# A change to a kernel

A Trainium2 kernel in raw Bass. Each change is traced through the code before it is run; then its result is given, and at the end why.

## The inputs

From the reference program:

~~~python
D_MODEL = 1024
BATCH = 1
SEQ = 256
DEPTH = 2
CHUNK = 64
Q_BLOCK = 128
ROPE_THETA = 10000.0
EPS = 1e-6
A_HEADS = 4
A_HEAD_DIM = 64
A_V_DIM = 2 * A_HEAD_DIM
B_HEADS = 8
B_KV_HEADS = 2
B_HEAD_DIM = 64
WINDOW = 128
WINDOW_CHUNKS = WINDOW // CHUNK
A_Q = A_HEADS * 2 * A_HEAD_DIM
A_K = A_HEADS * 2 * A_HEAD_DIM
A_V = A_HEADS * A_V_DIM
B_Q = B_HEADS * B_HEAD_DIM
B_K = B_KV_HEADS * B_HEAD_DIM
B_V = B_KV_HEADS * B_HEAD_DIM
L0_IN = A_Q + A_K + A_V + B_Q + B_K + B_V
L0_OUT = A_V + B_Q
L0_SPLIT = (A_Q, A_Q + A_K, A_Q + A_K + A_V, A_Q + A_K + A_V + B_Q,
            A_Q + A_K + A_V + B_Q + B_K)
C_HEADS = 16
C_Q_RANK = 256
C_KV_RANK = 128
C_NOPE = 64
C_ROPE = 32
C_V = 64
C_QK = C_NOPE + C_ROPE
C_IN = C_Q_RANK + C_KV_RANK + C_ROPE
C_OUT = C_HEADS * C_V
D_FF = 2816
N_EXPERTS = 8
TOP_K = 2
D_FF_EXPERT = 3584
kernel_name = "hybrid_diff_swa_mla_moe_trunk"
_drawn_inputs = setup_inputs
def setup_inputs(seed: int = 0) -> dict:
    key = jax.random.key(seed)
    ks = jax.random.split(key, 32)
    def w(k, shape, fan_in):
        return jax.random.normal(k, shape, jnp.float32) * fan_in ** -0.5
    def gain(k, n):
        return 1.0 + 0.05 * jax.random.normal(k, (n,), jnp.float32)
    return {
        "x": jax.random.normal(ks[0], (BATCH, SEQ, D_MODEL), jnp.float32),
        "l0_norm_attn": gain(ks[1], D_MODEL),
        "l0_w_in": w(ks[2], (D_MODEL, L0_IN), D_MODEL),
        "l0_a_q_norm": gain(ks[3], A_HEAD_DIM),
        "l0_a_k_norm": gain(ks[4], A_HEAD_DIM),
        "l0_a_lambda": 0.1 * jax.random.normal(ks[5], (4, A_HEAD_DIM), jnp.float32),
        "l0_a_subln": gain(ks[6], A_V_DIM),
        "l0_b_q_norm": gain(ks[7], B_HEAD_DIM),
        "l0_b_k_norm": gain(ks[8], B_HEAD_DIM),
        "l0_b_sinks": 0.5 * jax.random.normal(ks[9], (B_HEADS,), jnp.float32),
        "l0_w_out": w(ks[10], (L0_OUT, D_MODEL), L0_OUT),
        "l0_norm_ffn": gain(ks[11], D_MODEL),
        "l0_ffn_w_gu": w(ks[12], (D_MODEL, 2 * D_FF), D_MODEL),
        "l0_ffn_w_down": w(ks[13], (D_FF, D_MODEL), D_FF),
        "l1_norm_attn": gain(ks[14], D_MODEL),
        "l1_c_w_in": w(ks[15], (D_MODEL, C_IN), D_MODEL),
        "l1_c_q_lora_norm": gain(ks[16], C_Q_RANK),
        "l1_c_kv_lora_norm": gain(ks[17], C_KV_RANK),
        "l1_c_w_uq": w(ks[18], (C_Q_RANK, C_HEADS * C_QK), C_Q_RANK),
        "l1_c_w_ukv": w(ks[19], (C_KV_RANK, C_HEADS * (C_NOPE + C_V)), C_KV_RANK),
        "l1_c_q_norm": gain(ks[20], C_QK),
        "l1_c_k_norm": gain(ks[21], C_QK),
        "l1_c_w_out": w(ks[22], (C_OUT, D_MODEL), C_OUT),
        "l1_norm_ffn": gain(ks[23], D_MODEL),
        "l1_router": w(ks[24], (D_MODEL, N_EXPERTS), D_MODEL),
        "l1_exp_w_gu": w(ks[25], (N_EXPERTS, D_MODEL, 2 * D_FF_EXPERT), D_MODEL),
        "l1_exp_w_down": w(ks[26], (N_EXPERTS, D_FF_EXPERT, D_MODEL), D_FF_EXPERT),
    }
def setup_inputs(seed=0):
    import zlib
    import numpy as np
    out = dict(_drawn_inputs(seed))
    spreads = {}
    factors = {'l0_b_q_norm': 4.691,
     'l0_b_k_norm': 4.711,
     'l0_b_sinks': 8.0,
     'l1_c_q_lora_norm': 3.955,
     'l1_c_kv_lora_norm': 3.08,
     'l1_c_q_norm': 8.0,
     'l1_c_k_norm': 4.146}
    for name, (base, spread) in spreads.items():
        noise = np.random.default_rng([zlib.crc32(name.encode()), seed]).standard_normal(out[name].shape)
        drawn = base * np.exp(spread * noise) if base else spread * noise
        out[name] = __import__('jax').numpy.asarray(drawn.astype(out[name].dtype))
    for name, factor in factors.items():
        out[name] = (out[name] * factor).astype(out[name].dtype)
    return out
~~~

## The kernel

This version passes the check below. Parts that the changes do not touch are left out, as marked.

~~~python
import math
import numpy as np
import concourse.bass as bass
from concourse import mybir
from contextlib import ExitStack
P = 128
D = 1024
SEQ = 256
NT = SEQ // P
KC = D // P
CHUNK = 64
EPS = 1e-6
# ... lines 13 to 15 left out
ZB_Q, ZB_K, ZB_V = 1536, 2048, 2176
L0_IN = 2304
N_QK_A, N_QK_B = 16, 10
C_HEADS, C_NOPE, C_ROPE, C_V = 16, 64, 32, 64
C_QK = C_NOPE + C_ROPE
C_QR, C_KVR = 256, 128
# ... lines 22 to 26 left out
COLS = 512
RING = 6
SLOTS = 3
# ... lines 30 to 45 left out
UQ = dense_pieces("w_uq", C_QR, C_HEADS * C_QK)
UKV = [("w_ukv", 0, 0, 1, 2048)]
OUT1 = dense_pieces("w_out1", D, D)
def ffn_pieces():
# ... lines 50 to 52 left out
    for k, w in chunks:
        step = PIECE // w
        for kind in ("ffn_g", "ffn_u"):
            out += [(kind, k, c, c + step, w) for c in range(0, KC, step)]
# ... lines 57 to 83 left out
assert len(UQ) == SLOTS and NU % LOOP_HOMES == 0
# ... lines 85 to 104 left out
    return max(i0 for i0 in GATHERS if i0 <= i)
# ... lines 106 to 122 left out
STREAM = IN0 + OUT0 + FFN + IN1 + UKV + UQ + OUT1
FILL = (3, 3, 3, 3, 1)
# ... lines 125 to 136 left out
def first(pieces):
    return STREAM.index(pieces[0])
# ... lines 139 to 143 left out
X_LORA = X_NORM2 + 4
X_MERGE1 = X_LORA + 2
X_NORM3 = X_MERGE1 + 4
# ... lines 147 to 168 left out
def build(nc, A):
# ... lines 170 to 172 left out
    with ctx:
# ... lines 174 to 208 left out
        tabs = sb("tabs", [P, 1024])
        arena1 = sb("arena1", [P, 5120])
        arena2 = sb("arena2", [P, 8192])
        arena3 = sb("arena3", [P, 2560])
        z = arena1[:, 0:NT * L0_IN].rearrange("p (t n) -> p t n", t=NT)
        k1 = arena1[:, 0:NT * 1536].rearrange("p (t n) -> p t n", t=NT)
        v1 = arena1[:, 3072:3072 + NT * 1024].rearrange("p (t n) -> p t n", t=NT)
        triu = arena1[:, 0:P]
        iota = arena1[:, P:2 * P]
        ones = arena1[:, 2 * P:3 * P]
        tie = arena1[:, 384:448].rearrange("p (e f) -> p e f", e=NE)
        caps = arena1[:, 448:456]
        rank_at = arena1[:, 457:464]
        names = arena1[:, 465:472]
        fold = arena1[:, 472:480]
        rt = arena1[:, 512:1024]
        onehot_gated = arena1[:, 1024:1024 + NT * NE * CAP].rearrange("p (t e s) -> p t e s", t=NT, e=NE)
        aT_pair = arena1[:, 2560:3072].rearrange("p (j n) -> p j n", j=4)
        aT_third = arena1[:, 3072:3328].rearrange("p (j n) -> p j n", j=4)
        aT_last = tabs[:, 0:4 * CAP].rearrange("p (j n) -> p j n", j=4)
        tokens_in = arena1[:, 3328:3328 + KC * 2 * CAP]
# ... lines 230 to 240 left out
        packed_gated = arena1[:, 1024:1024 + NT * SLOT0[NE]].rearrange("p (t s) -> p t s", t=NT)
        scatT_blocks = arena2[:, 1536:3072].rearrange("p (b n) -> p b n", b=6)
        y_exp = arena2[:, 3840:4864]
        y_blocks = (y_exp, arena3[:, 0:1024])
        act_pair = arena2[:, 4864:5376]
        act_third = arena2[:, 5376:5888]
        act_last = arena2[:, 5888:6400]
        aux = arena2[:, 6400:7936].rearrange("p (g n) -> p g n", g=NG)
        gate = arena3[:, 1024:2560].rearrange("p (g n) -> p g n", g=NG)
        raw_gains = arena3[:, D:D + 4 * HD].rearrange("p (k d) -> p k d", k=4)
        raw_lam = arena3[:, D + 256:D + 512].rearrange("p (k d) -> p k d", k=4)
        raw_gains1 = arena3[:, D + 512:D + 704].rearrange("p (k d) -> p k d", k=2)
        sq = arena3[:, 0:1024]
        k_sq = arena3[:, 0:1024]
        q_sq = arena2[:, 2560:4096]
        probs = arena3[:, 0:2048].rearrange("p (b s m n) -> p b s m n", b=2, s=2, m=2)
        probsT = tabs[:, 0:1024].rearrange("p (b m n) -> p b m n", b=2, m=4)
        sig = arena3[:, 0:1024].rearrange("p (b n) -> p b n", b=2)
# ... lines 259 to 267 stand in the diff
        x_loaded = [sem(f"x_loaded{t}") for t in range(NT)]
        gains_loaded = sem("gains_loaded")
        idle_set = sem("idle_set")
        ident_loaded = sem("ident_loaded")
        early_loaded = sem("early_loaded")
        tab_in = sem("tab_in")
        lora_loaded = sem("lora_loaded")
        moe_loaded = sem("moe_loaded")
        ring_loaded = [sem(f"ring_loaded{i}") for i in range(RING)]
        hi_ready = sem("hi_ready")
        lo_ready = sem("lo_ready")
        used = sem("pieces_used")
        neg_half_set = sem("neg_half_set")
        tabs_built = sem("tabs_built")
        pool_step = sem("pool_step")
        dve_step = sem("dve_step")
# ... lines 284 to 300 left out
        qk_transposed = sem("qk_transposed")
        qkT_ready = sem("qkT_ready")
        scored = sem("scored")
        first_tile = sem("first_tile_done")
        qkT_copied = sem("qkT_copied")
# ... lines 306 to 314 left out
        probs_transposed = sem("probs_transposed")
        probsT_ready = sem("probsT_ready")
# ... lines 317 to 351 left out
        def per(value, e, step):
            return value if e is None else e * step + value
# ... lines 354 to 357 left out
        def _(sp):
            def load(u, src, n):
                if u >= RING:
                    sp.wait_ge(lo_ready, 2 * (u - RING + 1))
                sp.dma_start(ring[:, u % RING, 0:n], src).then_inc(ring_loaded[u % RING], 16)
# ... lines 363 to 366 left out
            for u, piece in enumerate(STREAM):
                n = piece_floats(piece)
                load(u, A["dense_tiles"][u, :, 0:n], n)
            def first_free(i):
                if i == 0:
                    sp.wait_ge(used, first(FFN) + len(FFN))
# ... lines 373 to 419 left out
        def _(pool):
# ... lines 421 to 425 left out
            for k, name in enumerate(("l0_a_q_norm", "l0_a_k_norm", "l0_b_q_norm", "l0_b_k_norm")):
# ... lines 427 to 429 left out
            pool.dma_start(arena3[:, D + 256:D + 512],
# ... lines 431 to 473 left out
            build_tables(lambda k: (tab1[:, k, :, 0:96], tab1[:, k, :, 96:128]), raw_gains1, 16, 64, 96)
# ... lines 475 to 478 left out
            for t in range(NT):
# ... lines 480 to 482 left out
                cos, sin = tab1[:, 1, t, C_NOPE:C_QK], tab1[:, 1, t, 96:128]
# ... lines 484 to 487 left out
                pool.tensor_scalar(k_rope[:, t, 64:65], k_rope[:, t, 64:65], C_QK * EPS, None, ALU.add)\
# ... lines 489 to 491 left out
            pool.wait_ge(qk_transposed, 24)
            pool.dma_start(triu, A["triu"]).then_inc(moe_loaded, 16)
            pool.dma_start(iota, A["iota"]).then_inc(moe_loaded, 16)
            pool.dma_start(arena1[:, 384:448], A["tie"]).then_inc(moe_loaded, 16)
            pool.dma_start(arena1[:, 448:480], A["order"]).then_inc(moe_loaded, 16)
# ... lines 497 to 505 left out
        def _(a):
# ... lines 507 to 511 left out
            def split_piece(u, n):
# ... lines 513 to 516 left out
                for half in halves:
                    for o0, o1, g in half:
                        hi, src = w_hi[:, u % SLOTS, o0:o1], ring[:, u % RING, o0:o1]
                        if g is None:
                            ins = a.activation(hi, src, ACT.Copy)
                        else:
                            ins = a.activation(hi, src, ACT.Copy, scale=gains[:, g:g + 1])
                    ins.then_inc(hi_ready, 3 - len(halves))
            def split_ahead(u):
                v = u + SLOTS
                if v < U0:
                    split_piece(v, piece_floats(STREAM[v]))
            def after(u, task=None):
                if task is not None:
                    a.wait_ge(used, u + 1)
                    task()
                split_ahead(u)
            def split_bank(i, dst, src):
                a.wait_ge(transposed, i + 1)
                a.activation(dst, src, ACT.Copy).then_inc(hi_split, 1)
            def split_half(i, t, g, b):
                split_bank(i, hT_hi[:, 4 * g:4 * g + 4, t * P:(t + 1) * P], bank(b).rearrange("p (c n) -> p c n", c=4))
# ... lines 539 to 545 stand in the diff
                    a.wait_ge(bias_ready, s0 // 2 + i + 1)
                    if i >= 2:
                        a.wait_ge(probs_transposed, s0 + 2 * i - 2)
                    sm = small[:, i % 2, :]
                    if kind == "AB" and j >= 2:
                        a.activation(sm[:, 16:20], sm[:, 12:16], ACT.Exp)
                    for s in range(2):
                        for m in range(2):
                            o, c = 2 * m + s, 4 * j + 2 * s + m
                            ins = a.activation(probs[:, i % 2, s, m, 0:nk],
                                               bank(6 * (i % 2) + m)[:, s * SEQ:s * SEQ + nk], ACT.Exp,
                                               bias=sm[:, 4 + o:5 + o], scale=q_scale[:, 0, t, c:c + 1],
                                               accum_out=sm[:, 8 + o:9 + o])
                        ins.then_inc(exp_done, 1)
                def copy_probs(j):
                    t, p = j // 8, j % 8
                    nb = (t + 1) * (1 if kind == "AB" and p < 4 else 2)
                    a.wait_ge(probs_transposed, s0 + j + 1)
                    if j >= 2:
                        a.wait_ge(pv_done, s0 + j - 1)
                    a.activation(probsT[:, j % 2, 0:nb, :],
                                 bank(2 + j % 2)[:, 0:nb * P].rearrange("p (b n) -> p b n", b=nb),
                                 ACT.Copy).then_inc(probsT_ready, 1)
                    if kind == "AB" and p == 5:
                        a.wait_ge(pv_done, s0 + 8 * t + 4)
                        for hd in range(A_HEADS):
                            c = R_OFF[R_SUB + t] + hd
                            ins = a.activation(h[:, t, hd * P:(hd + 1) * P], bank(4)[:, hd * P:(hd + 1) * P],
                                               ACT.Square, accum_out=stat[:, c:c + 1])
                        ins.then_inc(squared, 1)
                exps(0)
                exps(1)
# ... lines 578 to 583 stand in the diff
                        split_ahead(ahead[HI_AHEAD.index(j)])
                    if j == 4:
                        split_half(i0, 0, 0, 5)
                    if j == 5:
                        split_half(i0 + 1, 0, 1, 1)
                split_half(i0 + 2, 1, 0, 4)
                split_half(i0 + 3, 1, 1, 5)
            a.dma_start(ident[:, :], A["ident"]).then_inc(ident_loaded, 16)
            a.dma_start(gains[:, :], A["gains"]).then_inc(gains_loaded, 16)
            split_half(X_NORM0, 0, 0, 0)
            split_half(X_NORM0 + 1, 1, 0, 2)
            a.wait_ge(gains_loaded, 16)
            for u in range(3):
                split_piece(u, piece_floats(STREAM[u]))
# ... lines 598 to 605 left out
            for i, (_, n, c0, c1, w) in enumerate(IN0):
                def task():
                    q = IN0_ORDER.index(n)
                    for t in range(NT):
                        if q == 0:
                            a.wait_ge(rstd_ready, R_NORM0 + t + 1)
                        dst, src = z[:, t, n * COLS:n * COLS + w], bank((4 + 2 * q + t) % 8)[:, 0:w]
                        if n * COLS == ZB_Q:
                            dst = dst.rearrange("p (s m d) -> p m s d", s=4, m=2)
                            src = src.rearrange("p (m s d) -> p m s d", s=4, m=2)
                        evacuate(dst, src, stat[:, R_OFF[R_NORM0 + t]:R_OFF[R_NORM0 + t] + 1])
# ... lines 617 to 632 left out
            def copy_heads(i, dst, b):
                a.wait_ge(qk_transposed, i + 1)
                a.activation(dst, b, ACT.Copy).then_inc(qkT_ready, 1)
# ... lines 636 to 640 left out
            attention(0, "AB", range(len(IN0) - LATE, len(IN0)), X_MERGE0)
            for i in range(len(OUT0) - 2):
                after(first(OUT0) + i)
            f0 = first(FFN)
# ... lines 645 to 653 left out
            for i, (name, k, c0, c1, w) in enumerate(FFN):
# ... lines 655 to 685 left out
            for t in range(NT):
                if t == 0:
                    a.wait_ge(first_tile, F_IN1)
                else:
                    a.wait_ge(used, first(IN1) + len(IN1))
# ... lines 691 to 697 left out
                for c0, c1, acc in ((0, C_QR, stat[:, o:o + 1]), (C_QR, C_QR + C_KVR, stat[:, o + 1:o + 2]),
                                    (C_QR + C_KVR, C_IN, k_rope[:, t, 64:65])):
                    ins = a.activation(hflat[:, C_IN * t + c0:C_IN * t + c1], z1[:, t, c0:c1], ACT.Square,
                                       accum_out=acc)
                ins.then_inc(squared, 1)
                split_ahead(first(IN1) + t)
            for t in range(NT):
# ... lines 705 to 707 left out
                else:
                    a.wait_ge(used, first(UKV) + 1)
                kb = k1[:, t, :].rearrange("p (s n) -> p s n", n=C_QK)
                o = R_OFF[R_LORA + t]
                for n in range(4):
                    src = bank(4 * t + n).rearrange("p (s n) -> p s n", n=C_NOPE + C_V)
                    a.activation(kb[:, 4 * n:4 * n + 4, 0:C_NOPE], src[:, :, 0:C_NOPE], ACT.Copy,
# ... lines 715 to 720 left out
                if t == 0:
                    split_ahead(first(UKV))
            def query_copies(t):
# ... lines 724 to 726 left out
                else:
                    a.wait_ge(used, first(UQ) + len(UQ))
                o = R_OFF[R_LORA + t]
                for n in range(3):
                    a.activation(q1[t][:, n * COLS:(n + 1) * COLS], bank(4 * t + n), ACT.Copy,
                                 scale=stat[:, o:o + 1]).then_inc(q_evac, 1)
            def query_squares(t):
                a.wait_ge(q_evac, 3 * t + 3)
                if t:
                    a.wait_ge(ms_ready, R_KQ1 + NT + 1)
                a.activation(q_sq, q1[t], ACT.Square).then_inc(q_squared, 1)
            def last_values():
                vb = v1[:, 1, :].rearrange("p (s n) -> p s n", n=C_V)
                o = R_OFF[R_LORA + 1]
                for n in range(4):
                    src = bank(4 + n).rearrange("p (s n) -> p s n", n=C_NOPE + C_V)
                    ins = a.activation(vb[:, 4 * n:4 * n + 4, :], src[:, :, C_NOPE:], ACT.Copy,
                                       scale=stat[:, o + 1:o + 2])
# ... lines 745 to 765 stand in the diff
                a.wait_ge(transposed, X_NORM3 + 2 * g + 1)
                a.activation(x_cols[:, 4 * g:4 * g + 4, 0:P], bank(g).rearrange("p (c n) -> p c n", c=4), ACT.Copy)\
                    .then_inc(x_copied, 1)
                a.wait_ge(x_updated, 11 + g)
                norm_square(R_NORM3, g, h[:, g, :])
            for t in range(NT):
                o = R_OFF[R_NORM3 + t]
                a.wait_ge(rstd_ready, R_NORM3 + t + 1)
                a.activation(h[:, t, :], x[:, t, :], ACT.Copy, scale=stat[:, o:o + 1]).then_inc(h_ready, 1)
            a.wait_ge(router_step, 1)
            a.activation(rt[:, 0:16], rt[:, 16:32], ACT.Exp).then_inc(logit_exp, 1)
            def copy_tokens(i0):
                i0, i1 = GATHERS[i0]
                n, banks = SLOT0[i1] - SLOT0[i0], gather_banks(i0, i1)
                per_bank = KC // len(banks)
                xT = tokens_in[:, 0:KC * n].rearrange("p (c n) -> p c n", c=KC)
                for q, b in enumerate(banks):
                    a.wait_ge(gathered, gathered_through(i0) - len(banks) + q + 1)
# ... lines 784 to 795 left out
            def copy_scatters():
                for q, (b, blocks, n) in enumerate(((3, (0, 2), P), (4, (2, 4), P), (5, (4, 5), 96), (5, (5, 6), 64))):
# ... lines 798 to 872 left out
        def _(v):
# ... lines 874 to 878 left out
            def split_part(u, k):
                halves = piece_halves(u)
                v.wait_ge(hi_ready, 2 * u + (k + 1 if len(halves) == 2 else 2))
                for o0, o1, g in halves[k]:
                    lo, src = w_lo[:, u % SLOTS, o0:o1], ring[:, u % RING, o0:o1]
                    hi = w_hi[:, u % SLOTS, o0:o1].bitcast(f32)
                    if g is None:
                        ins = v.tensor_tensor(lo, src, hi, ALU.subtract)
                    else:
                        ins = v.scalar_tensor_tensor(out=lo, in0=src, scalar=gains[:, g:g + 1], in1=hi,
# ... lines 889 to 897 left out
            def after(u, task=None):
                if task is not None:
# ... lines 900 to 902 left out
            def split_bank(i, dst, hi, src):
                v.wait_ge(hi_split, i + 1)
                v.tensor_tensor(dst, src, hi.bitcast(f32), ALU.subtract).then_inc(lo_split, 1)
# ... lines 906 to 910 left out
                v.tensor_scalar(s, s, inv, EPS, ALU.mult, ALU.add).then_inc(ms_ready, 1)
            def norm_mean(r, nsq, t):
                v.wait_ge(squared, nsq + t + 1)
                mean_square(r + t, 1.0 / D)
            def rotate(zt, nh, width, lead, half, cos, sin):
                s = zt.rearrange("p (s n) -> p s n", n=width)
                tmp = rope_tmp[:, 0:nh * 2 * half].rearrange("p (s n) -> p s n", n=2 * half)
                link(v.tensor_tensor(tmp[:, :, 0:half], s[:, :, lead + half:lead + 2 * half],
                                     bc(sin[:, 0:half], 1, nh), ALU.mult))
                link(v.tensor_tensor(tmp[:, :, half:2 * half], s[:, :, lead:lead + half],
                                     bc(sin[:, half:2 * half], 1, nh), ALU.mult))
                link(v.tensor_tensor(s, s, bc(cos, 1, nh), ALU.mult))
                return v.tensor_tensor(s[:, :, lead:], s[:, :, lead:], tmp, ALU.add)
            def query_scale(t, c0, r, nh, scale):
# ... lines 925 to 931 stand in the diff
                    b = 6 * (i % 2)
                    sc = PS[:, b:b + 2, :].rearrange("p m (s n) -> p m s n", s=2)
                    fields = small[:, i % 2, :].rearrange("p (f m s) -> p f m s", m=2, s=2)
                    scale = q_scale[:, 1, t, 4 * j:4 * j + 4].rearrange("p (s m) -> p m s", s=2)
                    v.wait_ge(scored, s0 // 2 + i + 1)
                    ins = v.memset(sc[0:CHUNK, :, :, nk - CHUNK:nk], NEG)
                    if kind == "AB" and j >= 2:
                        if t == 1:
                            link(ins)
                            ins = v.memset(sc[CHUNK:P, :, :, 0:CHUNK], NEG)
                        link(ins)
                        link(v.tensor_reduce(fields[:, 0], sc[:, :, :, 0:nk], AX.X, ALU.max))
                        link(v.tensor_tensor(fields[:, 5], fields[:, 0], scale, ALU.mult))
                        link(v.tensor_tensor(fields[:, 1], fields[:, 5], sink_of(1, j), ALU.min))
# ... lines 946 to 953 left out
                def back(i):
# ... lines 955 to 958 left out
                    v.wait_ge(exp_done, s0 + 2 * i + 2)
                    if kind == "C":
# ... lines 961 to 976 left out
                    if kind == "AB" and j == 3:
                        v.wait_ge(squared, 11 + t)
                        mean_square(R_SUB + t, 1.0 / A_VD)
                def final(t, g):
                    v.wait_ge(pv_done, s0 + 8 * t + 4 * g + 4)
                    if kind == "AB" and g:
                        ins = v.tensor_tensor(h[:, t, 512:1024].rearrange("p (s n) -> p s n", n=HD),
                                              bank(5).rearrange("p (s n) -> p s n", n=HD),
                                              bc(rinv[:, t, 0:8], 2, HD), ALU.mult)
                    elif kind == "AB":
                        o = R_OFF[R_SUB + t]
                        v.wait_ge(rstd_ready, R_SUB + t + 1)
                        ha = h[:, t, 0:512].rearrange("p (s n) -> p s n", n=A_VD)
                        link(v.tensor_tensor(ha, bank(4).rearrange("p (s n) -> p s n", n=A_VD),
                                             bc(stat[:, o:o + 4], 2, A_VD), ALU.mult))
                        ins = v.tensor_tensor(ha, ha, bc(subln[:, :], 1, A_HEADS), ALU.mult)
                    else:
                        ins = v.tensor_tensor(h[:, t, g * 512:(g + 1) * 512].rearrange("p (s n) -> p s n", n=C_V),
                                              bank(4 + g).rearrange("p (s n) -> p s n", n=C_V),
                                              bc(rinv[:, t, 8 * g:8 * g + 8], 2, C_V), ALU.mult)
# ... lines 997 to 1002 stand in the diff
                        front(j + 2)
                    if j == 5:
                        split_half(i0, 0, 0, 5)
                    if j == 6:
                        split_half(i0 + 1, 0, 1, 1)
                    if j in LO_AHEAD:
                        split_ahead(ahead[LO_AHEAD.index(j)])
                    if j % 4 == (2 if kind == "C" else 3):
                        final(j // 4, 0)
                    if j % 4 == 3:
                        final(j // 4, 1)
                split_half(i0 + 2, 1, 0, 4)
                split_half(i0 + 3, 1, 1, 5)
                split_ahead(ahead[2])
# ... lines 1017 to 1019 left out
            def residual(pieces, k, between):
                u0 = first(pieces)
                v.wait_ge(early_out, 1 if pieces is OUT0 else 2)
# ... lines 1023 to 1025 left out
                between()
                v.wait_ge(first_tile, k)
                add_residual(0, 1, bank(1))
                v.wait_ge(used, u0 + len(pieces))
# ... lines 1030 to 1058 left out
            for i, (_, n, c0, c1, w) in enumerate(IN0):
# ... lines 1060 to 1089 left out
            def copy_heads(i, dst, b):
                v.wait_ge(qk_transposed, i + 1)
                v.tensor_copy(dst, b).then_inc(qkT_copied, 1)
# ... lines 1093 to 1100 left out
            attention(0, "AB", range(len(IN0) - LATE, len(IN0)), X_MERGE0)
            f0 = first(FFN)
# ... lines 1103 to 1120 left out
            for i, (name, k, c0, c1, w) in enumerate(FFN):
# ... lines 1122 to 1161 left out
            split_part(first(IN1) + 1, 0)
            add_ffn(0, 1)
            split_part(first(IN1) + 1, 1)
# ... lines 1165 to 1173 left out
            for t in range(NT):
# ... lines 1175 to 1181 left out
                split_ahead(first(IN1) + t)
            v.wait_ge(tabs_built, 2)
            half = C_ROPE // 2
            def key_sums(t):
# ... lines 1186 to 1190 left out
                v.tensor_scalar(s, s, k_rope[:, t, 64:65], 1.0 / C_QK, ALU.add, ALU.mult).then_inc(ms_ready, 1)
            def key_heads(t):
                r = R_KQ1 + t
                s = stat[:, R_OFF[r]:R_OFF[r] + C_HEADS]
                kb = k1[:, t, :].rearrange("p (s n) -> p s n", n=C_QK)
# ... lines 1196 to 1199 left out
            def values(t):
                vb = v1[:, t, :].rearrange("p (s n) -> p s n", n=C_V)
                o = R_OFF[R_LORA + t]
                for n in range(4):
                    src = bank(4 * t + n).rearrange("p (s n) -> p s n", n=C_NOPE + C_V)
                    v.wait_ge(k_ready, 4 * t + n + 1)
                    ins = v.tensor_scalar(vb[:, 4 * n:4 * n + 4, :], src[:, :, C_NOPE:], stat[:, o + 1:o + 2], None,
                                          ALU.mult)
                ins.then_inc(v_copied, 1)
            def query_sums(t):
                r = R_KQ1 + NT + t
                v.wait_ge(q_squared, t + 1)
                link(v.tensor_reduce(stat[:, R_OFF[r]:R_OFF[r] + C_HEADS],
                                     q_sq.rearrange("p (s n) -> p s n", n=C_QK), AX.X, ALU.add))
                mean_square(r, 1.0 / C_QK)
            def query_heads(t):
                rotated = rotate(q1[t], C_HEADS, C_QK, C_NOPE, half, tab1[:, 0, t, 0:96], tab1[:, 0, t, 96:128])
                return rotated.then_inc(qk_normed, 1)
            def transposed_heads(t, q):
                g = 3
                copy_heads(8 + 8 * q + 4 * t + g, (kT1, qT1)[q][0:C_QK, 4 * g:4 * g + 4, t * P:(t + 1) * P],
                           bank(4 * t + g)[0:C_QK, :].rearrange("p (s n) -> p s n", s=4))
            def query_scales(t):
                v.wait_ge(rstd_ready, R_KQ1 + NT + t + 1)
                query_scale(t, 0, R_KQ1 + NT + t, C_HEADS, C_QK ** -0.5)
            for t in range(NT):
                v.wait_ge(rstd_ready, R_LORA + t + 1)
                if t == 0:
                    values(t)
                key_sums(t)
                if t == 0:
                    split_ahead(first(UKV))
            key_heads(0)
            query_sums(0)
            key_heads(1)
            transposed_heads(0, 0)
            query_heads(0)
# ... lines 1237 to 1246 stand in the diff
                    .then_inc(x_copied_odd, 1)
            residual(OUT1, F_OUT1, lambda: copy_half(0))
            norm_mean(R_NORM3, 20, 0)
            copy_half(1)
            L = rt[:, 32:48]
            Lt = L.rearrange("p (t e) -> p t e", t=NT)
            norm_mean(R_NORM3, 20, 1)
            v.wait_ge(routed, 1)
            v.tensor_copy(logits_T, bank(4)[:, 0:SEQ]).then_inc(logits_out, 1)
            v.wait_ge(moe_loaded, 64)
            v.wait_ge(tabs_built, 3)
            v.wait_ge(folded, 1)
            v.wait_ge(rstd_ready, R_NORM3 + NT)
# ... lines 1260 to 1335 left out
            def pick(dst, src):
                link(v.tensor_tensor(picked, perm, bc(src, 1, M), ALU.mult))
# ... lines 1338 to 1435 left out
        def _(pe):
# ... lines 1437 to 1440 left out
            def keep_clock(b, n):
                for _ in range(n):
                    pe.matmul(bank(b), hT_hi[:, 0, 0:P], hT_hi[:, 0:2, :].rearrange("p c n -> p (c n)"),
                              start=True, stop=True)
# ... lines 1445 to 1447 left out
            def transpose_half(src, t, g, b):
                for c in range(4):
                    cc = 4 * g + c
                    ins = pe.transpose(bank(b)[:, c * P:(c + 1) * P], src[:, t, cc * P:(cc + 1) * P], ident[:, :])
# ... lines 1452 to 1454 left out
            def project(pieces, bank_of, ready):
                u0 = first(pieces)
                for i, (_, n, c0, c1, w) in enumerate(pieces):
                    for t in range(NT):
                        ready(i, n, c0, t)
                        ins = piece_products(u0 + i, t, bank_of(n, t)[:, 0:w])
                    ins.then_inc(used, 1)
            def piece_products(u, t, out):
                return chunk_products(u, t, out, STREAM[u][2], STREAM[u][3])
            def chunk_products(u, t, out, k0, k1):
                c0, w = STREAM[u][2], STREAM[u][4]
                s = u % SLOTS
                for c in range(k0, k1):
                    o = (c - c0) * w
                    piece_wait(u, o)
# ... lines 1470 to 1476 stand in the diff
                    nk = P * (t + 1)
                    if i >= 2:
                        pe.wait_ge(exp_done, s0 + 2 * i - 2)
                    for s in range(2):
                        p = 2 * (i % 4) + s
                        for m in range(2):
                            if kind == "AB":
                                r = slice(m * HD, (m + 1) * HD)
                                q = qkT0[r, p if p < 4 else 8 + p - 4, t * P:(t + 1) * P]
                                kk = qkT0[r, 4 + p if p < 4 else 12, 0:nk]
                            else:
                                q = qT1[0:C_QK, 2 * p + m, t * P:(t + 1) * P]
                                kk = kT1[0:C_QK, 2 * p + m, 0:nk]
                            ins = pe.matmul(bank(6 * (i % 2) + m)[:, s * SEQ:s * SEQ + nk], q, kk, start=True, stop=True)
                    ins.then_inc(scored, 1)
                def transposes(i):
                    t, p = i // 8, i % 8
                    maps = 1 if kind == "AB" and p < 4 else 2
                    if maps == 1:
                        pe.wait_ge(probs_ready, 4 * t + p + 1)
                    else:
                        pe.wait_ge(exp_done, s0 + i + 1)
                    if i >= 2:
                        pe.wait_ge(probsT_ready, s0 + i - 1)
# ... lines 1501 to 1506 left out
                def values(i):
                    t, p = i // 8, i % 8
                    pe.wait_ge(probsT_ready, s0 + i + 1)
# ... lines 1510 to 1513 left out
                    maps = 1 if kind == "AB" and p < 4 else 2
                    for m in range(maps):
                        if kind == "AB" and p < 4:
                            out = bank(4)[:, p * P:(p + 1) * P]
                            col, w = ZA_V + p * A_VD, A_VD
                        elif kind == "AB":
                            hd = p - 4 + 4 * m
                            out = bank(5)[:, hd * HD:(hd + 1) * HD]
                            col, w = ZB_V + m * HD, HD
                        else:
                            hd = 2 * p + m
                            out = bank(4 + hd // 8)[:, (hd % 8) * C_V:(hd % 8 + 1) * C_V]
                            col, w = hd * C_V, C_V
                        for b in range(t + 1):
                            vv = (z if kind == "AB" else v1)[:, b, col:col + w]
                            ins = pe.matmul(out, probsT[:, i % 2, m * (t + 1) + b, :], vv,
# ... lines 1530 to 1543 stand in the diff
                        pe.wait_ge(exp_done, s0 + 14)
                        transpose_half(h, 0, 1, 1)
                    if i == 7:
# ... lines 1547 to 1552 stand in the diff
                chunk_products(u0, 0, bank(0), 1, 2)
                for g in range(2):
                    pe.wait_ge(merged, m0 + 3 + g)
                    transpose_half(h, 1, g, 4 + g)
                chunk_products(u0, 0, bank(0), 2, 4)
                pe.wait_ge(lo_split, i0 + 2)
                chunk_products(u0 + 1, 0, bank(0), 4, 8).then_inc(early_out, 1)
            pe.wait_ge(idle_set, 1)
            idle_clock(7, 3)
            pe.wait_ge(ident_loaded, 16)
            for g in range(2):
                for t in range(NT):
                    if g == 0:
                        pe.wait_ge(x_loaded[t], 16)
                    transpose_half(x, t, g, 2 * t + g)
            def bank0(n, t):
# ... lines 1569 to 1575 left out
            project(IN0, bank0, ready0)
            pe.wait_ge(evacuated, 10)
            for t in range(NT):
                pe.wait_ge(qk_normed, 3 + t)
                for g in range(4):
                    for j in range(4 * g, min(4 * g + 4, 13)):
                        if j < 8:
                            src = z[:, t, j * P:(j + 1) * P]
                        else:
                            src = z[:, t, ZB_Q + (j - 8) * P:ZB_Q + (j - 7) * P]
                        ins = pe.transpose(bank(4 * t + g)[:, (j % 4) * P:(j % 4 + 1) * P], src, ident[:, :])
                    ins.then_inc(qk_transposed, 1)
            pe.wait_ge(qkT_ready, 4)
            pe.wait_ge(qkT_copied, 4)
            attention(0, "AB", OUT0, X_MERGE0)
            def first_halves(updated, banks):
                for t in range(NT):
                    pe.wait_ge(x_updated, updated + t)
                    transpose_half(x, t, 0, banks[t])
            def rest_of_out(pieces, i0, updated, banks):
                u0 = first(pieces)
# ... lines 1597 to 1601 left out
                first_halves(updated, banks)
# ... lines 1603 to 1605 left out
            f0 = first(FFN)
# ... lines 1607 to 1615 left out
            for i, (name, k, c0, c1, w) in enumerate(FFN):
# ... lines 1617 to 1663 left out
            u = first(IN1)
# ... lines 1665 to 1681 left out
            u = first(UKV)
# ... lines 1683 to 1692 left out
                    ins = product(bank(4 * t + n), hT_hi[:, 2, t * P:(t + 1) * P], hT_lo[:, 2, t * P:(t + 1) * P],
                                  w_hi[:, u % SLOTS, o:o + COLS], w_lo[:, u % SLOTS, o:o + COLS], True, True)
                ins.then_inc((first_tile, used)[t], 1)
            for t in range(NT):
                pe.wait_ge((v_copied, v_ready)[t], 1)
                for n in range(len(UQ)):
                    u = first(UQ) + n
                    for c in range(C_QR // P):
                        o = c * COLS
                        piece_wait(u, o)
                        ins = product(bank(4 * t + n), hT_hi[:, c, t * P:(t + 1) * P], hT_lo[:, c, t * P:(t + 1) * P],
                                      w_hi[:, u % SLOTS, o:o + COLS], w_lo[:, u % SLOTS, o:o + COLS],
                                      c == 0, c == C_QR // P - 1)
                    if t:
# ... lines 1707 to 1735 stand in the diff
                transpose_half(x, t, 1, 2 * t + 1)
            pe.wait_ge(x_copied, 2)
            pe.wait_ge(x_copied_odd, 2)
            for j in range(2):
                for q in range(4):
                    c = 2 * q + j
                    ins = pe.matmul(PS[GROUP * q:GROUP * (q + 1), 4, 0:SEQ], rw_gained[:, c, :], x_cols[:, c, :],
                                    start=j == 0, stop=j == 1)
            ins.then_inc(routed, 1)
            pe.wait_ge(logits_out, 1)
            pe.wait_ge(moe_loaded, 64)
            for t in range(NT):
                ins = pe.matmul(bank(5)[:, t * NE:(t + 1) * NE], logits_T[:, t * P:(t + 1) * P], fold,
                                start=True, stop=True)
# ... lines 1750 to 1761 left out
            def gather(i0):
                pe.wait_ge(h_ready, NT)
                i0, i1 = GATHERS[i0]
                n, banks = SLOT0[i1] - SLOT0[i0], gather_banks(i0, i1)
                per_bank = KC // len(banks)
                for q, b in enumerate(banks):
# ... lines 1768 to 1785 left out
            def scatter(weights, y, n, banks, halves=(0, 1)):
                for half in halves:
                    for t in range(NT):
                        pe.matmul(bank(banks[2 * half + t]), weights[0:n, t * P:(t + 1) * P],
                                  y[0:n, half * COLS:(half + 1) * COLS], start=True, stop=True).then_inc(scattered, 1)
            def scatter_block(b, banks, halves=(0, 1)):
                scatter(scatT_blocks[:, b, :], y_blocks[b % 2], BLOCK0[b + 1] - BLOCK0[b], banks, halves)
            def transpose_scatters():
                pe.wait_ge(onehot_ready, 2 * MARKS)
                for b in range(6):
                    s0, s1 = BLOCK0[b], BLOCK0[b + 1]
                    for t in range(NT):
                        o = 256 * (b % 2) + P * t
                        ins = pe.transpose(bank(3 + b // 2)[0:s1 - s0, o:o + P], packed_gated[:, t, s0:s1], ident[:, :])
# ... lines 1800 to 1817 left out
            def expert(p, i, e, ng, last):
                gb, tb, sb_ = groups_before(p, i), transposes_before(p, i), scatters_before(p, i)
                ab = X_ACT + 4 * gb
                def transpose_acts(k):
# ... lines 1822 to 1826 left out
                    for src, b, m in jobs:
                        for j in range(4):
                            cols = src[0:m, j // 2 * 256:(j // 2 + 1) * 256].rearrange("p (n s) -> p s n", s=2)
# ... lines 1830 to 1842 left out
                for n, (kind, k, c) in enumerate(EXP):
                    if kind == "gu" and k == 0:
# ... lines 1845 to 1850 left out
                    if kind == "d" and c == 0:
# ... lines 1852 to 1866 left out
                    for g in range(ng):
                        if kind == "gu":
# ... lines 1869 to 1888 left out
                    if kind == "gu" and k == 0 and c == KC - 1:
# ... lines 1890 to 1899 left out
                    if kind == "gu" and k and c == (3 if k < SETS else 1):
# ... lines 1901 to 1904 left out
                    if kind == "d" and k == SETS - 1 and c == CHUNKS_DN - 2:
# ... lines 1906 to 1939 left out
def dense_tiles(inputs):
    src = {"w_in0": "l0_w_in", "w_out0": "l0_w_out", "w_in1": "l1_c_w_in", "w_uq": "l1_c_w_uq", "w_ukv": "l1_c_w_ukv",
           "w_out1": "l1_c_w_out", "ffn_g": "l0_ffn_w_gu", "ffn_u": "l0_ffn_w_gu", "ffn_d": "l0_ffn_w_down"}
    tiles = np.zeros((U0, P, PIECE), np.float32)
    for u, piece in enumerate(STREAM):
        name, n, c0, c1, w = piece
        rows, n0 = columns(inputs[src[name]]), n * COLS
# ... lines 1947 to 1968 left out
def expert_tiles(gu, down):
    tiles = np.empty((NE, NU, P, PIECE), np.float32)
    halves = gu.reshape(NE, KC, P, 2, FFE)
    for n, (kind, k, c) in enumerate(EXP):
        if kind == "d":
# ... lines 1974 to 1981 left out
def kernel(**inputs):
# ... lines 1983 to 1993 left out
    for name, arr in data.items():
        arrays[f"in_{name}"] = arr
        A[name] = nc.dram_tensor(f"in_{name}", arr.shape, mybir.dt.from_np(arr.dtype), kind="ExternalInput").ap()
    A["out"] = nc.dram_tensor("out_0", data["x"].shape, mybir.dt.float32, kind="ExternalOutput").ap()
# ... lines 1998 to 2000 left out
~~~

## The check

Each version is built for the chip and then run in the instruction-level simulator with its race detector on. The run must end, and the outputs must be finite and agree with the reference within bounds. A version can fail by a data race, a semaphore race, a deadlock, NaN or inf, wrong values, a read of memory that it has not written, or a refusal by the build. The simulator fills memory that was never written with NaN and refuses most reads of bytes that still belong to an earlier tile.

## Change 1, to the kernel above

~~~diff
--- before.py
+++ after.py
@@ -259,9 +259,9 @@
         act = arena3[:, 1024:2048].rearrange("p (b n) -> p b n", b=2)
         hflat = h[:, :, :].rearrange("p t n -> p (t n)")
         rope_tmp = hflat[:, 1536:2048]
-        q1 = (hflat[:, 0:1536], arena3[:, 1024:2560])
+        q1 = (hflat[:, 0:1536], arena1[:, 0:1536])
         tab0 = tabs[:, 0:1024].rearrange("p (k t c d) -> p k t c d", k=4, t=NT, c=2)
-        tab1 = tabs[:, 0:512].rearrange("p (k t c) -> p k t c", k=2, t=NT)
+        tab1 = arena3[:, 2048:2560].rearrange("p (k t c) -> p k t c", k=2, t=NT)
         PS = ctx.enter_context(nc.psum_tensor("PS", [P, 8, COLS], f32))
         def bank(b):
             return PS[:, b, :]
@@ -539,7 +539,7 @@
             def norm_square(r, t, out):
                 a.activation(out, x[:, t, :], ACT.Square,
                              accum_out=stat[:, R_OFF[r + t]:R_OFF[r + t] + 1]).then_inc(squared, 1)
-            def attention(s0, kind, ahead, i0):
+            def attention(s0, kind, ahead, i0, second_queries=None):
                 def exps(i):
                     t, j = i // 4, i % 4
                     nk = P * (t + 1)
@@ -578,6 +578,8 @@
                 for j in range(8):
                     copy_probs(2 * j)
                     copy_probs(2 * j + 1)
+                    if j == 0 and second_queries is not None:
+                        second_queries()
                     if j + 2 < 8:
                         exps(j + 2)
                     if j in HI_AHEAD:
@@ -745,21 +747,22 @@
                 ins.then_inc(v_ready, 1)
             def transposed_heads(t, q, groups):
                 for g in groups:
-                    b = 2 + g if t and q else 4 * t + g
+                    b = (5, 2, 3, 5)[g] if t and q else 4 * t + g
                     copy_heads(8 + 8 * q + 4 * t + g, (kT1, qT1)[q][0:C_QK, 4 * g:4 * g + 4, t * P:(t + 1) * P],
                                bank(b)[0:C_QK, :].rearrange("p (s n) -> p s n", s=4))
             last_values()
             query_copies(0)
             query_squares(0)
+            transposed_heads(0, 0, range(3))
+            a.wait_ge(qk_transposed, 12)
             query_copies(1)
-            transposed_heads(0, 0, range(3))
             query_squares(1)
             transposed_heads(1, 0, range(3))
             transposed_heads(0, 1, range(2))
             a.wait_ge(ms_ready, R_KQ1 + 2 * NT)
             transposed_heads(0, 1, range(2, 3))
-            transposed_heads(1, 1, range(4))
-            attention(16, "C", [first(UQ) + i for i in range(len(UQ))], X_MERGE1)
+            attention(16, "C", [first(UQ) + i for i in range(len(UQ))], X_MERGE1,
+                      lambda: transposed_heads(1, 1, range(4)))
             for i in range(len(OUT1) - 2):
                 after(first(OUT1) + i)
             for g in range(2):
@@ -925,7 +928,7 @@
                 s = stat[:, R_OFF[r]:R_OFF[r] + nh]
                 link(v.tensor_scalar(q_scale[:, 0, t, c0:c0 + nh], s, scale, None, ALU.mult))
                 link(v.tensor_scalar(q_scale[:, 1, t, c0:c0 + nh], s, -scale, None, ALU.mult))
-            def attention(s0, kind, ahead, i0):
+            def attention(s0, kind, ahead, i0, second_queries=None):
                 def front(i):
                     t, j = i // 4, i % 4
                     nk = P * (t + 1)
@@ -997,6 +1000,8 @@
                     ins.then_inc(merged, 1)
                 front(0)
                 front(1)
+                if second_queries is not None:
+                    second_queries()
                 for j in range(8):
                     back(j)
                     if j + 2 < 8:
@@ -1237,10 +1242,11 @@
             query_sums(1)
             transposed_heads(1, 0)
             query_scales(0)
-            query_heads(1)
             transposed_heads(0, 1)
-            query_scales(1)
-            attention(16, "C", [first(UQ) + i for i in range(len(UQ))], X_MERGE1)
+            def second_queries():
+                query_heads(1)
+                query_scales(1)
+            attention(16, "C", [first(UQ) + i for i in range(len(UQ))], X_MERGE1, second_queries)
             def copy_half(g):
                 v.wait_ge(transposed, X_NORM3 + 2 * g + 2)
                 v.tensor_copy(x_cols[:, 4 * g:4 * g + 4, P:2 * P], bank(2 + g).rearrange("p (c n) -> p c n", c=4))\
@@ -1470,7 +1476,7 @@
                     ins = product(out, hT_hi[:, c, t * P:(t + 1) * P], hT_lo[:, c, t * P:(t + 1) * P],
                                   w_hi[:, s, o:o + w], w_lo[:, s, o:o + w], c == 0, c == KC - 1)
                 return ins
-            def attention(s0, kind, pieces, i0, between=None):
+            def attention(s0, kind, pieces, i0, second_queries=None):
                 m0, u0 = s0 // 4, first(pieces)
                 def scores(i):
                     t = i // 4
@@ -1530,14 +1536,24 @@
                                             start=b == 0, stop=b == t)
                     ins.then_inc(pv_done, 1)
                 scores(0)
-                if between is not None:
-                    between()
+                if second_queries is not None:
+                    pe.wait_ge(qkT_copied, 6)
                 scores(1)
+                if second_queries is not None:
+                    pe.wait_ge(qkT_ready, 13)
+                    pe.wait_ge(qkT_copied, 7)
                 for i in range(8):
-                    if i < len(FILL):
+                    if second_queries is not None and i == 1:
+                        scores(3)
+                        pe.wait_ge(qkT_ready, 16)
                         keep_clock(2, FILL[i])
-                    if i + 2 < 8:
-                        scores(i + 2)
+                    else:
+                        if second_queries is not None and i == 2:
+                            pe.wait_ge(qkT_ready, 17)
+                        if i < len(FILL):
+                            keep_clock(2, FILL[i])
+                        if i + 2 < 8:
+                            scores(i + 2)
                     transposes(2 * i)
                     transposes(2 * i + 1)
                     if i == 5:
@@ -1547,6 +1563,8 @@
                         chunk_products(u0, 0, bank(0), 0, 1)
                     values(2 * i)
                     values(2 * i + 1)
+                    if second_queries is not None and i == 0:
+                        second_queries()
                     if i == 4:
                         pe.wait_ge(merged, m0 + 2)
                         transpose_half(h, 0, 0, 5)
@@ -1707,29 +1725,28 @@
                         ins.then_inc(used, 1)
                     elif n == len(UQ) - 1:
                         ins.then_inc(first_tile, 1)
-            def transpose_heads1(src, bank0):
-                for g in range(4):
+            def transpose_heads1(src, banks):
+                for g, b in enumerate(banks):
+                    if b in banks[:g]:
+                        pe.wait_ge(qkT_ready, 14)
                     for j in range(4):
                         hd = 4 * g + j
-                        ins = pe.transpose(bank(bank0 + g)[0:C_QK, j * P:(j + 1) * P],
+                        ins = pe.transpose(bank(b)[0:C_QK, j * P:(j + 1) * P],
                                            src[:, hd * C_QK:(hd + 1) * C_QK], ident[:, :])
                     ins.then_inc(qk_transposed, 1)
             for t in range(NT):
                 pe.wait_ge(qk_normed, 5 + t)
                 pe.wait_ge(q_evac, 3 * t + 3)
-                transpose_heads1(k1[:, t, :], 4 * t)
+                transpose_heads1(k1[:, t, :], range(4 * t, 4 * t + 4))
             pe.wait_ge(qk_normed, 7)
             pe.wait_ge(qkT_ready, 7)
             pe.wait_ge(qkT_copied, 5)
-            transpose_heads1(q1[0], 0)
+            transpose_heads1(q1[0], range(4))
             pe.wait_ge(qkT_ready, 12)
-            def last_heads():
+            def second_queries():
                 pe.wait_ge(qk_normed, 8)
-                pe.wait_ge(qkT_ready, 13)
-                pe.wait_ge(qkT_copied, 7)
-                transpose_heads1(q1[1], 2)
-                pe.wait_ge(qkT_ready, 17)
-            attention(16, "C", OUT1, X_MERGE1, last_heads)
+                transpose_heads1(q1[1], (5, 2, 3, 5))
+            attention(16, "C", OUT1, X_MERGE1, second_queries)
             rest_of_out(OUT1, X_MERGE1, 9, (0, 2))
             for t in range(NT):
                 pe.wait_ge(x_updated, 11 + t)
~~~

### Trace

**Step 1, the diff in order.**
- Layout: `q1[1]` moves from `arena3[:, 1024:2560]` to `arena1[:, 0:1536]`; `tab1` moves from `tabs[:, 0:512]` to `arena3[:, 2048:2560]`.
- ACT attention: new argument `second_queries`, called at j == 0 after `copy_probs(1)`.
- ACT tail: heads (1,1) use banks (5,2,3,5); the first three (0,0) copies precede `query_copies(1)`, with a new wait `qk_transposed` 12; the (1,1) copies move into attention.
- DVE: `query_heads(1)` and `query_scales(1)` move after `front(1)`.
- PE attention: `between` goes; waits on `qkT_copied` 6 and 7 and `qkT_ready` 13, 16 and 17 are placed around scores; `second_queries()` follows the values of i == 0.
- PE `transpose_heads1`: takes a bank list, with wait 14 on a repeated bank.

**Step 2, counters.** Layer 0 leaves `qk_transposed` 8, `qkT_ready` 4, `qkT_copied` 4. `copy_heads` waits i+1 with i = 8+8q+4t+g. So `qk_transposed` reads k t=0: 9..12, k t=1: 13..16, q t=0: 17..20, q t=1: 21..24. ACT raises `qkT_ready` to 5,6,7 (k0 g0..2), 8,9,10 (k1), 11,12 (q0 g0,g1), 13 (q0 g2), 14..17 (q1). DVE raises `qkT_copied` to 5 (k0 g3), 6 (k1 g3), 7 (q0 g3).

**Step 3, does `q1[1]` overwrite live keys?** It is exactly `k1[:, 0, :]`. The last readers are the k t=0 transposes. ACT executes `a.wait_ge(qk_transposed, 12)` before `query_copies(1)`, and those transposes required `qk_normed` 5, so DVE's `key_heads(0)` is finished too. `k1[:, 1]` starts at 1536 and `v1` at 3072, both untouched.

**Step 4, the other end of the same bytes.** Pool DMAs `triu` into arena1 0:128, `iota` into 128:256, and tie and order into 384:480, all now inside `q1[1]`. They stand behind `pool.wait_ge(qk_transposed, 24)`. Count 24 is attached to the last transpose reading `q1[1]`, and matmuls complete in program order on TensorE, so all sixteen heads have been read. That PE block waited `qk_normed` 8, which follows DVE's wait on `q_squared` 2, so ACT's square read is covered as well.

**Step 5, `tab1` and `probs`.** `probs` spans arena3 0:2048 (2·2·2·256); `tab1` starts at 2048. `probsT` takes all 1024 of `tabs`, so the old place would have been overwritten by `copy_probs(0)` while `query_heads(1)` read it; the new place avoids this. `raw_gains1` is 1536:1728, `act` ends at 2048, `sig` and `k_sq` at 1024. Among the printed views only the MoE `gate` covers 2048:2560, and it belongs after the router. Size is 2·2·128 = 512, which fits. The pool lines that load and build the table, and the definition of `z1`, are left out; the printed build call goes through the name `tab1`.

**Step 6, scratch.** `rope_tmp` is hflat 1536:2048, 16·32 = 512. `q1[0]` ends at 1536. Could `final(0, ...)` spoil `q1[1]` or the temporary? It writes hflat 0:1024 at j = 2 and 3, later on DVE. `final(1, ...)` reaches 1536:2048 only after pv counts that require `qk_normed` 8. `q1[0]` was transposed before `scores(0)`. All ordered.

**Step 7, ACT/PE order before attention.** ACT now waits for k t=0 transposes before evacuating query tile 1. Can PE be blocked on that evacuation? PE runs all UQ products first, needing `v_copied` and `v_ready`, then t=0 transposes with `qk_normed` 5 and `q_evac` 3, both produced earlier. DVE's `key_heads(0)` precedes any wait on `q_squared` 2. Then ACT reaches `q_evac` 6 and PE takes t=1 into banks 4..7. No cycle. Earlier writes into `kT1` use g0..2, beside DVE's g3, after the same tile's transposes.

**Step 8, scores(0), scores(1).** PE has waited `qkT_ready` 12: banks 0 and 1 are copied (11,12), and banks 4,5,6 (8,9,10). `scores(0)` uses heads 0..3, g0. `qkT_copied` 6 frees bank 7; `scores(1)` uses heads 4..7, banks 6,7. Next, waits 13 and 7 free banks 2 and 3.

**Step 9, i = 0.** `keep_clock(2, 3)` writes bank 2, free by 13. `scores(2)` reads heads 8..11 (13) into banks 0,1, waiting `exp_done` 18. Transposes 0,1 go to banks 2,3; `values(0)` and `values(1)` wait `probsT_ready` 17 and 18, so both banks have been read. Their outputs are in bank 4. Then `second_queries` writes 5, 2, 3. Bank 5's old k1 g1 was copied at 9, and values reach bank 5 only at p = 4. For g = 3, 5 is in `(5,2,3)`, so `qkT_ready` 14 holds the overwrite until ACT has read g0.

**Step 10, deadlock in that exchange.** PE waits `qk_normed` 8. DVE passes `front(0)` (scored 9) and `front(1)` (scored 10), both raised already, then rotates. ACT has passed `exps(1)` and `copy_probs(1)`; its copies wait 21..24. ACT g0 gives 14, PE g3 gives 24, ACT gives 17. DVE `query_scales(1)` needs an rstd derived from `query_sums(1)`, done before attention. `back(0)` and `front(2)` need `exp_done` 18 and scored 11, both available.

**Step 11, i = 1.** `scores(3)` waits `exp_done` 20 and reads g3 of q0 (`qkT_copied` 7), into banks 6,7. Wait 16 covers banks 2 (15) and 3 (16) before `keep_clock` and transposes 2,3. ACT may still read g3 in bank 5; values 2,3 write bank 4. There is no shared bank.

**Step 12, i = 2 and last.** Wait 17 precedes `scores(4)`, which needs q1 g0 (14) and k1 g0 (8), and precedes `values(4)` into bank 5. Scores 5..7 need later groups, all ready. i = 6 and 7 issue no scores. With `None`, layer 0 takes the unchanged else branch.

**Step 13, removed waits and legality.** The old 13, 7 and 17 all reappear before their uses. DVE `transposed_heads(0,1)` writes `qT1` still after `query_sums(1)`, and ACT keeps its `ms_ready` wait. `q_scale` writes for t=1 are disjoint from the t=0 fields being read, and `front(4)` comes later on DVE. `range` slices accept `b in banks[:g]`. All new operands start at partition 0 with legal engines.

**Step 14, weighing.** No printed line yields a fault. The riskiest new access is the write of `q1[1]` over `k1[:, 0]`, closed by `a.wait_ge(qk_transposed, 12)`; next is bank 5's double use, closed by wait 14 and wait 17. The remaining doubt is the unseen users of arena3 2048:2560. The forecast is a pass.

Verdict before the run: it passes the check (chance of passing: 87 in 100).

### Result

The version passed the check.

## Why change 1 passed

A near version failed with a data race:

~~~text
RaceCondition: Single-core race (core 0)
WRITE(tabs) without proper synchronization with prior op READ(tabs) which is DVE instruction #433, but this WRITE is only synchronized with DVE instructions through #432.
Prior Instruction I-8511 : DVE TensorTensor out=[dt.float32@h_tok_set+1536:[[2048, 128], [32, 16], [1, 16]]] in=[dt.float32@arena1_set+80:[[5120, 128], [96, 16], [1, 16]], dt.float32@tabs_set+224:[[1024, 128], [0, 16], [1, 16]]] op=AluOpType.mult  update:S[dve_step]++1
[cut]
~~~

From that version to this one:

~~~diff
--- before.py
+++ after.py
@@ -262,5 +262,5 @@
         q1 = (hflat[:, 0:1536], arena1[:, 0:1536])
         tab0 = tabs[:, 0:1024].rearrange("p (k t c d) -> p k t c d", k=4, t=NT, c=2)
-        tab1 = tabs[:, 0:512].rearrange("p (k t c) -> p k t c", k=2, t=NT)
+        tab1 = arena3[:, 2048:2560].rearrange("p (k t c) -> p k t c", k=2, t=NT)
         PS = ctx.enter_context(nc.psum_tensor("PS", [P, 8, COLS], f32))
         def bank(b):
~~~

The easiest break is the move of `query_heads(1)` into DVE attention, after `front(1)`. It still reads the tables through `tab1[:, 0, t, 0:96]` and `tab1[:, 0, t, 96:128]`, while ACT has started `copy_probs(0)` and `copy_probs(1)`. Those write `probsT`, which is all of `tabs[:, 0:1024]`. Their waits are `probs_transposed` (for j < 2 only that one), which says nothing about the rotation.

The line that keeps this right is `tab1 = arena3[:, 2048:2560]`. `probs` covers `arena3[:, 0:2048]`, so the tables meet neither buffer.

The near version differs only there. Its message names a DVE mult reading `arena1` at +80 and `tabs` at +224 into h at +1536. The 80 is lead 64 plus half 16 of `q1[1]`. The 224 is k = 0, t = 1 (128) plus column 96. The output is `rope_tmp`. That is the first multiply of `rotate` in `query_heads(1)`. The writer is not printed; likely it is an ACT `copy_probs`. In the kernel before the change, `query_heads(1)` stood ahead of attention and the table could share `tabs`.

The rule comes from the code and the message: a buffer's reuse must be ordered after its last reader, or be elsewhere.

On a chip. No chip run of this version is shown, and a pass in the simulator leaves that open.

The trace in hindsight. The forecast was right. Step 5 decided it: it named the overwrite of the old table place by `copy_probs(0)` during `query_heads(1)`, which is the near version's race, and the move that removes it. Recounting gives the same `qk_transposed` 9 to 24, `qkT_ready` 5 to 17, `qkT_copied` 5 to 7, and exp waits 18 and 20. Step 14 ranked the write of `q1[1]` over `k1[:, 0]` as riskiest, closed by `a.wait_ge(qk_transposed, 12)`; that closure holds, though no run without the wait is shown. Step 5 rested on left-out lines for the pool table build and for `z1`, and placed `gate` after the router by inference; the pass settles these doubts for the simulator.

To carry over. When a late reader is moved into a phase that overlays its operands, list every buffer it reads, constant tables included, and check each against the phase's scratch views and the waits of their writers.
